# A change to a kernel

A Trainium2 kernel in raw Bass. Each change is traced through the code before it is run; then its result is given, and at the end why.

## The inputs

From the reference program:

~~~python
D_MODEL = 2048
BATCH = 1
SEQ = 256
DEPTH = 1
HEAD_DIM = 128
N_HEADS = D_MODEL // HEAD_DIM
MIX_W = N_HEADS * HEAD_DIM
A_HEADS = 3 * N_HEADS // 8
C_HEADS = N_HEADS // 4
B_HEADS = N_HEADS - A_HEADS - C_HEADS
A_W = A_HEADS * HEAD_DIM
B_W = B_HEADS * HEAD_DIM
C_W = C_HEADS * HEAD_DIM
DIL_PATTERNS = ((128, 1), (512, 4), (2048, 16))
BAND_BLK = 128
NSA_KV = 2
NSA_GROUP = B_HEADS // NSA_KV
KV_W = NSA_KV * HEAD_DIM
CMP_LEN = 32
CMP_STRIDE = 16
SLC_LEN = 64
SLC_TOPN = 8
NSA_WINDOW = 512
FORCE = 1e4
MOBA_BLK = 256
MOBA_TOPK = 3
GATHER_QBLK = 16
REL_BUCKETS = 32
REL_MAX_DIST = 1024
PEER_HEADS = 8
PEER_NKEYS = 128
PEER_EXPERTS = PEER_NKEYS * PEER_NKEYS
PEER_DQ = 256
PEER_TOPK = 16
PEER_TOKBLK = 128
PLE_DIM = 256
EPS = 1e-6
PROJ_SPLITS = (A_W, A_W, A_W, B_W, KV_W, KV_W, KV_W, KV_W, KV_W, KV_W, 3 * B_HEADS, C_W, C_W, C_W)
PROJ_COLS = sum(PROJ_SPLITS)
PROJ_BOUNDS = tuple(int(c) for c in np.cumsum(PROJ_SPLITS)[:-1])
_drawn_inputs = setup_inputs
def setup_inputs(seed: int = 0) -> dict:
    key = jax.random.key(seed)
    k = jax.random.split(key, 20)
    f32 = jnp.float32
    def nrm(kk, shape, scale):
        return jax.random.normal(kk, shape, f32) * scale
    return {
        'x': nrm(k[0], (BATCH, SEQ, D_MODEL), 1.0),
        'p': nrm(k[1], (DEPTH, BATCH, SEQ, PLE_DIM), 1.0),
        'ln_mix': 1.0 + nrm(k[2], (DEPTH, D_MODEL), 0.02),
        'w_in': nrm(k[3], (DEPTH, D_MODEL, PROJ_COLS), D_MODEL ** -0.5),
        'cmp_wk': nrm(k[4], (DEPTH, CMP_LEN, HEAD_DIM, HEAD_DIM), (CMP_LEN * HEAD_DIM) ** -0.5),
        'cmp_wv': nrm(k[5], (DEPTH, CMP_LEN, HEAD_DIM, HEAD_DIM), (CMP_LEN * HEAD_DIM) ** -0.5),
        'cmp_pos': nrm(k[6], (DEPTH, CMP_LEN, HEAD_DIM), 0.1),
        'out_norm': 1.0 + nrm(k[7], (DEPTH, MIX_W), 0.02),
        'w_out': nrm(k[8], (DEPTH, MIX_W, D_MODEL), MIX_W ** -0.5),
        'rel_bias': nrm(k[9], (REL_BUCKETS, N_HEADS), 0.5),
        'ln_ffn': 1.0 + nrm(k[10], (DEPTH, D_MODEL), 0.02),
        'peer_wq': nrm(k[11], (DEPTH, D_MODEL, PEER_HEADS * PEER_DQ), D_MODEL ** -0.5),
        'peer_keys': nrm(k[12], (DEPTH, PEER_HEADS, 2, PEER_NKEYS, PEER_DQ // 2), (PEER_DQ // 2) ** -0.5),
        'peer_u': nrm(k[13], (DEPTH, PEER_EXPERTS, D_MODEL), D_MODEL ** -0.5),
        'peer_v': nrm(k[14], (DEPTH, PEER_EXPERTS, D_MODEL), PEER_HEADS ** -0.5),
        'ln_ple': 1.0 + nrm(k[15], (DEPTH, D_MODEL), 0.02),
        'ple_gate': nrm(k[16], (DEPTH, D_MODEL, D_MODEL), D_MODEL ** -0.5),
        'ple_proj': nrm(k[17], (DEPTH, PLE_DIM, D_MODEL), PLE_DIM ** -0.5),
        'ln_final': 1.0 + nrm(k[18], (D_MODEL,), 0.02),
    }
def setup_inputs(seed=0):
    import zlib
    import numpy as np
    out = dict(_drawn_inputs(seed))
    spreads = {}
    factors = {'out_norm': 2.83, 'ln_ffn': 8.617, 'ln_ple': 64.0, 'ln_final': 8.126}
    for name, (base, spread) in spreads.items():
        noise = np.random.default_rng([zlib.crc32(name.encode()), seed]).standard_normal(out[name].shape)
        drawn = base * np.exp(spread * noise) if base else spread * noise
        out[name] = __import__('jax').numpy.asarray(drawn.astype(out[name].dtype))
    for name, factor in factors.items():
        out[name] = (out[name] * factor).astype(out[name].dtype)
    return out
~~~

## The kernel

This version passes the check below. Parts that the changes do not touch are left out, as marked.

~~~python
import math
import numpy as np
import concourse.bass as bass
from concourse import mybir
SEQ, D, HD = 256, 2048, 128
P = 128
TT = SEQ // P
KT = D // P
A_H, B_H, C_H, KV = 6, 6, 4, 2
NH = A_H + B_H + C_H
GROUP = B_H // KV
GATES = 3 * B_H
# ... lines 13 to 15 left out
PEER_H, NKEYS, TOPK = 8, 128, 16
# ... lines 17 to 36 left out
def accumulators():
    of_chunk, last_of_group, count = [], [], 0
# ... lines 39 to 57 left out
GRING = 8
SIDE, SIDE_FROM = 8, 4
SLOTS = PEER_H * TOPK
VBLK = 3
VGATH = 704
# ... lines 63 to 65 left out
VROWS = 8
VBODY = 8
TOKB = 4
RLEN = 384
def bias_table():
# ... lines 71 to 80 left out
    count = (dist <= 128).astype(int) + (dist % 4 == 0) + (dist % 16 == 0)
# ... lines 82 to 107 left out
        self.eng.nop(nofuse=True)
    def enter(self, turn, per_turn):
        self.before, self.per_turn = self.n, per_turn
# ... lines 111 to 114 left out
def build(nc, x, p, ln_mix, w_in, cmp_wk, cmp_wv, cmp_pos, out_norm, w_out, rel_bias, ln_ffn,
# ... lines 116 to 129 left out
    KB = 1024
# ... lines 131 to 157 left out
    scores = at("scores", 168 * KB, [P, TT * PEER_H, 2, NKEYS])
    keys = at("keys", 176 * KB, [P, 2 * PEER_H, HD])
# ... lines 160 to 168 left out
    HOTS = [2, 4]
    o_spread = [190 * KB, 160 * KB]
    tsl = [at("tsl0", 198 * KB, [P, 3, P]), at("tsl1", 201 * KB, [P, 3, P])]
    hots = [[at(f"hots_{t}_{b}", o_spread[t] + 4 * b * KB, [P, 2, TOKB, NKEYS]) for b in range(HOTS[t])] for t in range(TT)]
# ... lines 173 to 177 left out
    vrow = [at(f"vrow{r}", 16 * KB + 4 * VGATH * r, [P, VGATH]) for r in range(5)]
    vrow += [at(f"vrow{r}", 160 * KB + 8 * VDENSE + 4 * VGATH * (r - 5), [P, VGATH]) for r in (5, 6)]
# ... lines 180 to 208 left out
    ident = place("ident", [P, P])
# ... lines 210 to 213 left out
    vrow.append(at("vrow_last", cursor[0], [P, VGATH]))
    slot_idx = place("slot_idx", [P, 2, TT * SLOTS])
# ... lines 216 to 222 left out
    slot_row = place("slot_row", [P, TT * SLOTS], i32)
    slot_coef = place("slot_coef", [P, TT * SLOTS])
# ... lines 225 to 243 left out
    vidx = [place(f"vidx{r}", [P, TT, VBODY // 2], i32) for r in range(2)]
    assert base + cursor[0] <= nc.sbuf_usable_end, (base + cursor[0], nc.sbuf_usable_end)
    SPREAD_BANK = [6, 7, 0, 1]
    banks = nc.alloc_psum_tensor("banks", [P, 8, 512], fp32)
    bank = [banks[:, b, :] for b in range(8)]
    X_BANKS = [(4, 8), (0, 4)]
    iotap = bank[2][:, 0:NKEYS]
    v_blocks = [slice(sum(VCOLS[:b]), sum(VCOLS[:b + 1])) for b in range(VBLK)]
# ... lines 252 to 283 left out
    TURNS_BEFORE = {s: sum(TURNS[t] for t in stages[:n]) for n, s in enumerate(stages)}
# ... lines 285 to 297 left out
    routed, gate_exp = sem("expert_rows"), sem("gate_exp")
# ... lines 299 to 301 left out
    fetched = [sem(f"rows_fetched{r}") for r in range(GRING)]
    eaten = sem("rows_used")
    side_landed, side_made, side_dotted = sem("side_row_landed"), sem("side_products"), sem("side_dots")
    gelu_ready = sem("gelu_ready")
    tsl_mm, tsl_sb = [[sem(f"{n}{t}") for t in range(TT)] for n in ("slots_transposed", "slots_copied")]
# ... lines 307 to 313 left out
    vidx_ready, v_used = sem("vidx_ready"), sem("v_rows_used")
    U_FETCHES = [PEER_H * TT * TOPK // GRING] * GRING
    U_FETCHES[SIDE % GRING] -= TT * PEER_H - SIDE_FROM
    coef_ready, pp_out, pp_in, p_in = sem("coef_ready"), sem("pp_out"), sem("pp_in"), sem("p_in")
    pt2_mm, pt2_sb, pp_mm, pp_sb = sem("p_transposed"), sem("p_copied"), sem("pp_mm"), sem("pp_sb")
    ple_added, out_sem = sem("ple_added"), sem("out_written")
    fin_root, v_final, sums_added = sem("final_root"), sem("v_last_products"), sem("v_sums_added")
    sqrt_done = sem("final_root_taken")
# ... lines 322 to 327 stand in the diff
    CMP_PARTS = 4
    CALL_AT = {2 * AT_GROUP[VW // 2] + 2 + c: c for c in range(3 * B_H + A_H)}
    CALL_AT |= {2 * AT_GROUP[KCC // 2 + 1] + 1 + n: 3 * B_H + A_H + n for n in range(C_H)}
    IN_CHUNKS = 2 * NG["in"]
    SUM_X_AT, ROOT_X_AT = (4, 6), 4
    GATE_AT, GATE_TR_AT, CMP_AT, CMP_TR_AT = 5, 7, (12, 13, 15, 17), (18, 19)
    CMP_LOAD_AT = (8, 10, 12, 14)
    LAST_B, LAST_A = 2 * AT_GROUP[VW // 2] + 1 + 3 * B_H, 2 * AT_GROUP[VW // 2] + 1 + 3 * B_H + A_H
# ... lines 336 to 338 left out
    for c, call in enumerate(CALLS):
        if call[7]:
            HEAD_ORD[call[4]] = len(HEAD_ORD)
    LAST = {c: call[4] for c, call in enumerate(CALLS) if call[8]}
# ... lines 343 to 352 left out
    PEER_STEPS = TT * PEER_H
    def dots_through(s):
        return (SIDE_FROM * TOPK + (TOPK - 1) * (s - SIDE_FROM)) if not isinstance(s, int) or s >= SIDE_FROM else s * TOPK
    def slot_free(s, k):
        return (TOPK - 1) * (s - SIDE_FROM) + SIDE_FROM * TOPK - GRING + k + 1
    PAIRS = PEER_STEPS // 2
    HALF = PAIRS // TT
    SPREADS = P // TOKB
    PER_STEP = SPREADS // PEER_H
    PICK_AT = 13
    V_TURNS = NKEYS // VBODY
# ... lines 364 to 380 left out
    with block:
        @block.sync
        def _(sp):
# ... lines 384 to 391 left out
            def stream(stage, ngroups, after=None, between=None):
# ... lines 393 to 395 left out
                def turn(i, peeled, narrow=False):
                    for r in range(RING):
                        if not peeled:
# ... lines 399 to 402 left out
                        if stage == "gate" and not peeled:
                            sp.nop(nofuse=True)
                        if narrow:
                            sp.dma_start(raw[r][:, :, :], view[:, r % 2, :, bass.ds(col, CHUNK_C)])\
                                .then_inc(landed[r], 16)
                        else:
                            sp.dma_start(wide(raw[r]), wide_view[:, r, :, bass.ds(2 * i * CHUNK_C, 2 * CHUNK_C)])\
# ... lines 410 to 419 left out
            for n in range(IN_CHUNKS):
# ... lines 421 to 424 left out
                rows_ = slice(half * CHUNK_K * P, (half + 1) * CHUNK_K * P)
# ... lines 426 to 433 left out
                if n in CMP_LOAD_AT:
                    kv, part = divmod(CMP_LOAD_AT.index(n), 2)
                    ls = slice(part * CMP_LEN // 2, (part + 1) * CMP_LEN // 2)
# ... lines 437 to 472 left out
            sp.wait_ge(routed, PEER_STEPS)
            sp.wait_ge(spread_sb[0], SPREADS)
            vview = v_dense.rearrange("(c q) d -> q c d", q=P)
            def v_load(c, r):
                sp.dma_start(vraw[r % VRING][:, :], vview[:, bass.ds(c, 1), :]
                             .rearrange("q o d -> q (o d)")).then_inc(v_landed[r % VRING], 16)
            for c in range(VBODY):
# ... lines 480 to 482 left out
            with sp.Fori(1, V_TURNS) as i:
                for r in range(VBODY):
                    sp.wait_ge(v_lo_mm, VBODY * i + r - VRING + 1)
                    v_load(VBODY * i + r, r)
# ... lines 487 to 489 left out
            for tt in range(TT):
                for half in range(2):
                    cols = slice(half * D // 2, (half + 1) * D // 2)
# ... lines 493 to 496 left out
        def _(pool):
            pool.memset(ident[:, :], 0.0).then_inc(pool_step, 1)
# ... lines 499 to 503 left out
            pool.affine_select(out=ident[:, :], in_=ident[:, :], compare_op=ALU.not_equal, fill=1.0, base=0,
# ... lines 505 to 512 left out
            for n, g in enumerate((ln_ffn, ln_ple)):
# ... lines 514 to 524 left out
            for kv, unit in ((0, KC), (1, VC)):
                for g in range(KV):
                    a = pr[:, unit + g, :]
                    win = bass.AP(tensor=a.tensor, offset=a.offset, ap=[a.ap[0], [1, CMP_LEN], [CMP_STRIDE, NCMP]])
# ... lines 529 to 534 left out
            tile1 = bass.AP(tensor=rdram.tensor, offset=P - 1, ap=[shift, heads, [1, SEQ]])
            tile0 = bass.AP(tensor=rdram.tensor, offset=SEQ - 1, ap=[shift, heads, [1, P]])
# ... lines 537 to 555 left out
            def unpack(s):
                pool.wait_ge(chosen, 2 * (s + 1))
                pool.nop(nofuse=True)
# ... lines 559 to 570 left out
            def name_experts(s, b):
                slots = bass.ds(s * TOPK, TOPK)
# ... lines 573 to 577 left out
                ps.did(pool.tensor_copy(slot_idx[:, :, slots], picked[:, :, :]))
# ... lines 579 to 582 left out
                pool.tensor_copy(expert[b][:, :], bidxf[:, 1, :]).then_inc(routed, 1)
                ps.did(pool.tensor_copy(slot_row[:, slots], bidxf[:, 1, :]))
                ps.wait_apart()
                pool.wait_ge(routed, s + 1)
            PICK_STEPS = 11
            SIDE_AT, PIECES_AT = 10, (3, 4, 5, 6)
            PIECE = D // len(PIECES_AT)
            def side_fetch(s, b, row):
                pool.wait_ge(side_dotted, s - SIDE_FROM + 1)
                pool.nop(nofuse=True)
                pool.indirect_dma_start(row[:, :], None, peer_u[0],
                                        bass.IndirectOffsetOnAxis(ap=expert[b][:, SIDE:SIDE + 1], axis=0))\
                    .then_inc(side_landed, 16)
            def side_product(s, row, tt, n):
                if n == 0:
                    pool.wait_ge(side_landed, 16 * (s - SIDE_FROM + 1))
                    pool.nop(nofuse=True)
                cols = slice(n * PIECE, (n + 1) * PIECE)
                pool.tensor_tensor(row[:, cols], row[:, cols], xn[:, tt, cols], ALU.mult).then_inc(side_made, 1)
            def fetch(pairs, peeled, last=False, rings=2 * [late_rows], sides=2 * [None], before=None):
                for b in range(2):
                    s, ring, side = pairs * 2 + b, rings[b], sides[b]
                    if b == 1:
                        before = sides[0]
                    if not peeled and b == 0:
                        pool.nop(nofuse=True)
                    for k in range(TOPK):
                        slot = k % GRING
                        if before is not None and k in PIECES_AT:
                            side_product(s - 1, before[0], before[1], PIECES_AT.index(k))
                        if side is None or k != SIDE:
                            if peeled and b == 0:
# ... lines 615 to 618 left out
                            else:
                                if peeled and k < WQ_AHEAD:
                                    pool.wait_ge(mm_done["wq"], WQ_RING + WQ_AHEAD)
                                pool.wait_ge(eaten, s * TOPK + k - GRING + 1)
                            pool.nop(nofuse=True)
                            dst = ring[slot]
                            pool.indirect_dma_start(dst[:, :], None, peer_u[0],
                                                    bass.IndirectOffsetOnAxis(ap=expert[b][:, k:k + 1], axis=0))\
                                .then_inc(fetched[slot], 16)
# ... lines 628 to 636 left out
            pool.wait_ge(routed, 1)
# ... lines 638 to 644 left out
            fetch(3, False, rings=2 * [early_rows], sides=late_side, before=early_side[1])
            second_side = 2 * [(side_row, 1)]
            fetch(HALF, False, sides=second_side, before=late_side[1])
            with pool.Fori(HALF + 1, PAIRS - 1) as i:
                ps.enter(i - HALF - 1, 2 * PICK_STEPS)
                fetch(i, False, sides=second_side, before=second_side[1])
            ps.leave(PAIRS - 2 - HALF)
            fetch(PAIRS - 1, False, last=True, sides=second_side, before=second_side[1])
            for n in range(len(PIECES_AT)):
                side_product(PEER_STEPS - 1, side_row, 1, n)
            by_tile = slot_row[:, :].rearrange("p (t s) -> p t s", t=TT)
# ... lines 656 to 667 stand in the diff
                    if not first and j % TT == 0:
                        pool.wait_ge(v_used, TT * c0 + j + TT - VROWS)
                        pool.nop(nofuse=True)
                    pool.indirect_dma_start(vrow[j][:, :], None, v_gathered,
                                            bass.IndirectOffsetOnAxis(ap=idx[:, j % TT, j // TT:j // TT + 1], axis=0))\
# ... lines 673 to 678 stand in the diff
                pool.wait_ge(hot2_ready, q + 1)
                pool.nop(nofuse=True)
# ... lines 681 to 693 stand in the diff
            with pool.Fori(1, V_TURNS - 1) as i:
                v_fetch(i, 0)
                v_fetch(i, 1)
            v_fetch(V_TURNS - 1, 0, last=True)
            v_fetch(V_TURNS - 1, 1, last=True)
            pool.wait_ge(clo_ready, NKEYS)
            split_first_lo("gate")
            pool.wait_ge(gain_in, 48)
            for g in range(NG["gate"] - 1):
                pool.wait_ge(ple_added, g + 1)
                cols = slice(g * CHUNK_C, (g + 1) * CHUNK_C)
# ... lines 705 to 707 left out
        def _(act):
# ... lines 709 to 713 left out
            def half_high(c):
# ... lines 715 to 718 left out
                ks = slice(h * XK, (h + 1) * XK)
                act.copy(whi[n % 2][:, ks, :], raw[n][:, ks, :]).then_inc(hi_ready["in"], 1)
            def split_hi(stage, turn, r, peeled):
                act.wait_ge(landed[r], 16 * (TURNS_BEFORE[stage] + turn + 1))
                if not (peeled and r < 2):
                    act.wait_ge(mm_done[stage], RING * turn + r - 1)
                act.copy(whi[r % 2][:, :, :], raw[r][:, :, :]).then_inc(hi_ready[stage], 1)
            def run(stage, take, presplit=0, beside_first=None, beside=None, after_splits=None):
                def turn(i, peeled, last=False):
                    if not peeled or presplit < 1:
                        split_hi(stage, i, 0, peeled)
                    if not peeled and take:
                        take(2 * i - 1, 1)
                    if not peeled or presplit < 2:
                        split_hi(stage, i, 1, peeled)
                    if peeled and beside_first:
# ... lines 735 to 737 left out
                    split_hi(stage, i, 2, peeled)
                    if take:
                        take(2 * i, 0)
                    split_hi(stage, i, 3, peeled)
                turns = NG[stage] // 2
                turn(0, True)
                with act.Fori(1, turns - 1) as i:
# ... lines 745 to 751 left out
            act.copy(zsum[0][:, 0:1], ones[:, 0:1]).then_inc(side_dotted, 1)
# ... lines 753 to 764 left out
            def gate_weights_hi():
                act.wait_ge(wg_in, 16)
                act.copy(wghi[:, :, :], wg[:, :, :]).then_inc(gate_split, 1)
# ... lines 768 to 777 left out
            def copy_low_product(j):
# ... lines 779 to 782 left out
                act.copy(pr[:, unit, :], in_bank(j)[:, SEQ:2 * SEQ]).then_inc(low_copied, 1)
            def exps(c):
# ... lines 785 to 789 left out
                for tt, cols in ((0, slice(0, w0)), (1, slice(w0, w))):
                    act.activation(pb[c % 3][:, cols], sc[c % 2][:, cols], ACT.Exp, bias=negmax[c % 2][:, tt:tt + 1],
                                   accum_out=zsum[c % 2][:, tt:tt + 1]).then_inc(s_prob, 1)
            def copy_pt(c):
# ... lines 794 to 797 left out
                act.copy(pts[c % 2][0:rows_, 0:w], bank[4][0:rows_, 0:w]).then_inc(s_pts, 1)
            def head_out(c):
                h = LAST[c]
                act.wait_ge(s_pv, c + 1)
                act.copy(pr[:, Q_UNIT[h], :], bank[6 + HEAD_ORD[h] % 2][:, 0:SEQ]).then_inc(s_ot, 1)
# ... lines 803 to 811 left out
            def y_high(n):
# ... lines 813 to 815 left out
                act.copy(xthi[:, a:b, :], heads(n, Q_UNIT)).then_inc(y_hi, 1)
# ... lines 817 to 859 left out
            def row_squares(g):
# ... lines 861 to 863 left out
                cols = slice(g * CHUNK_C, (g + 1) * CHUNK_C)
# ... lines 865 to 867 left out
            def take_keys(n):
                act.wait_ge(kt_mm, n + 1)
                act.copy(keyst[:, 4 * n:4 * n + 4, :], bank[6 + n % 2][:, :].rearrange("p (a k) -> p a k", a=4))\
# ... lines 871 to 885 left out
            def take_queries(g):
# ... lines 887 to 889 left out
                act.copy(qt[:, g % 4, :, :], bank[g % 2][:, :].rearrange("p (u t) -> p u t", u=2)).then_inc(evac["wq"], 1)
            def take_scores(g):
                act.wait_ge(sc_mm, g + 1)
                for tt in range(TT):
                    act.activation(scores[:, tt * PEER_H + g, :, :],
                                   bank[2 + g % 2][:, 2 * tt * NKEYS:2 * (tt + 1) * NKEYS].rearrange("p (c k) -> p c k", c=2),
                                   ACT.Copy, scale=rstd[:, tt:tt + 1]).then_inc(sc_sb, 1)
            def route_exp(turn, b, peeled):
# ... lines 898 to 903 left out
            def step_scores(s):
                act.wait_ge(s1_read, 4 * s)
                act.copy(s1[:, :, :], scores[:, bass.ds(s, 1), :, :].rearrange("p o c k -> p (o c) k"))\
                    .then_inc(s1_ready, 1)
            def copy_x(tt):
                act.copy(xps[tt][:, :], xn[:, tt, :]).then_inc(x_copied, 1)
# ... lines 910 to 913 left out
            def side_dot(s, b, row):
                act.wait_ge(side_made, 4 * (s - SIDE_FROM + 1))
                act.activation(row[:, :], row[:, :], ACT.Copy, accum_out=dots[b][:, SIDE:SIDE + 1]).then_inc(side_dotted, 1)
            def gelu(turn, b, side=None):
                s = 2 * turn + b
                if side is not None:
                    side_dot(s, b, side)
                    act.wait_ge(side_dotted, s - SIDE_FROM + 2)
# ... lines 922 to 929 left out
            def first_tile_queries(g):
                act.wait_ge(first_queries, g + 1)
                act.copy(qt[:, g, :, 0:P], bank[g][:, 0:2 * P].rearrange("p (u t) -> p u t", u=2)).then_inc(first_sb, 1)
# ... lines 933 to 936 left out
            def second_tile_queries(g):
                act.wait_ge(mm_done["wq"], WQ_PER * (g + 1))
                act.copy(qt[:, g, :, P:SEQ], bank[3 - g][:, 0:2 * P].rearrange("p (u t) -> p u t", u=2))\
# ... lines 940 to 967 left out
            act.wait_ge(sc_sb, TT * PEER_H)
            step_scores(5)
            for k in range(PLE // P):
                act.wait_ge(pt2_mm, k + 1)
                act.copy(ptt[:, k, :], bank[2 + k][:, 0:SEQ]).then_inc(pt2_sb, 1)
            for n in range(8):
                act.wait_ge(pp_mm, n + 1)
                tt, cb = n // 4, n % 4
                act.copy(pp_made[:, tt, cb * 512:(cb + 1) * 512], bank[n % 2][:, :]).then_inc(pp_sb, 1)
# ... lines 977 to 981 left out
            def take_spread(tt, q, m):
                act.wait_ge(spread_mm[tt], q + 1)
                act.copy(spread[:, tt, :, bass.ds(TOKB * q, TOKB)].rearrange("p i t -> p t i"),
                         bank[SPREAD_BANK[m % HOTS[tt]]][:, :].rearrange("p (t i) -> p t i", t=TOKB)).then_inc(spread_sb[tt], 1)
            def tile0_hots(q, m, peeled):
                if not (peeled and m < 2):
                    act.wait_ge(spread_mm[0], q - 1)
                h = [hot1[0][m % 2], hot2[0][m % 2]]
                for c in range(2):
                    for a in range(TOKB):
                        act.activation(h[c][:, a, :], iota[:, :], ACT.Abs, scale=-1.0,
                                       bias=tsl[0][:, c, bass.ds(TOKB * q + a, 1)]).then_inc(hot_dist, 1)
                act.wait_ge(hot_dist, 2 * TOKB * (q + 1))
                act.activation(h[1][:, :, :], h[1][:, :, :], ACT.Relu, scale=-1.0, bias=ones[:, 0:1])\
                    .then_inc(hot_unit, 1)
                act.activation(h[0][:, :, :], h[0][:, :, :], ACT.Relu, scale=-1.0, bias=ones[:, 0:1])\
                    .then_inc(hot_ready, 1)
                act.wait_ge(hot_unit, q + 1)
                for a in range(TOKB):
                    act.activation(h[1][:, a, :], h[1][:, a, :], ACT.Copy,
# ... lines 1002 to 1007 stand in the diff
                        step_scores(2 * i + b + 2)
                    if spreading:
                        q = (2 * (i - HALF) + b) * PER_STEP
                        for m in range(PER_STEP):
                            tile0_hots(q + m, m, first and b == 0)
                            if m >= 1:
                                take_spread(0, q + m - 1, m - 1)
                        take_spread(0, q + PER_STEP - 1, PER_STEP - 1)
# ... lines 1016 to 1031 stand in the diff
            act.wait_ge(spread_sb[1], SPREADS)
            def v_halves(i, r, peeled=False):
                c = VBODY * i + r
                if not (peeled and r < 2):
                    act.wait_ge(v_lo_mm, c - 1)
                act.copy(chi[r % 2][:, :, :], spread[:, :, bass.ds(c, 1), :].rearrange("p a o t -> p a (o t)"))\
                    .then_inc(chi_ready, 1)
                act.wait_ge(v_landed[r % VRING], 16 * (VBODY // VRING * i + r // VRING + 1))
                if not (peeled and r < 2):
                    act.wait_ge(v_hi_mm, c - 1)
                act.copy(vhi[r % 2][:, :], vraw[r % VRING][:, :]).then_inc(vhi_ready, 1)
            for r in range(VBODY):
                v_halves(0, r, True)
            with act.Fori(1, V_TURNS) as i:
                for r in range(VBODY):
# ... lines 1047 to 1051 left out
            for n, blk in enumerate(T_BLOCKS):
# ... lines 1053 to 1058 left out
            act.wait_ge(v_used, TT * SLOTS)
# ... lines 1060 to 1066 left out
            def group_squares(group):
                cols = bass.ds(group * CHUNK_C, CHUNK_C)
                for tt in range(TT):
                    act.activation(squares[:, tt, cols], hres[:, tt, cols], ACT.Square,
                                   accum_out=ssqs[:, tt, bass.ds(group, 1)]).then_inc(ple_sq, 1)
            def sigmoid_out(group, parity):
                act.wait_ge(mm_done["gate"], products_for(group))
                first = isinstance(group, int) and group == 0
                if not first:
                    act.wait_ge(ple_added, group)
                for tt in range(TT):
                    cols = slice(tt * CHUNK_C, (tt + 1) * CHUNK_C)
                    act.activation(sig[parity][:, cols], group_sum("gate", group)[:, tt, :], ACT.Sigmoid, scale=rstd[:, tt:tt + 1])\
                        .then_inc(evac["gate"], 1)
                if not first:
# ... lines 1082 to 1090 left out
            for tt in range(TT):
                act.wait_ge(mm_done["gate"], 2 * NG["gate"] + tt)
                cols = slice(tt * CHUNK_C, (tt + 1) * CHUNK_C)
# ... lines 1094 to 1106 left out
        def _(dve):
            st = Steps(dve, dve_step)
            def norm_piece(name, b):
                tt, cols = b // 4, slice(b % 4 * 512, (b % 4 + 1) * 512)
# ... lines 1111 to 1118 left out
            def half_low(c):
                n, h = divmod(c, 2)
                dve.wait_ge(hi_ready["in"], c + 1)
                ks = slice(h * XK, (h + 1) * XK)
# ... lines 1123 to 1175 left out
            def biased(c):
# ... lines 1177 to 1180 left out
                if kind == "full":
                    w, w0 = RLEN, P
                    spans = [(slice(0, RLEN), bias[:, bh, :])]
                else:
                    w, w0 = NCMP0 + NCMP, NCMP0
                    spans = [(slice(0, w0), bias[:, bh, CMP_LEN - 1:P:CMP_STRIDE]),
                             (slice(w0, w), bias[:, bh, P + CMP_LEN - 1:RLEN:CMP_STRIDE])]
# ... lines 1188 to 1191 left out
                for tt, cols in ((0, slice(0, w0)), (1, slice(w0, w))):
# ... lines 1193 to 1317 left out
            def best_keys(s, peeled):
                dve.wait_ge(s1_ready, s + 1)
                if not peeled:
                    dve.wait_ge(unpacked, 2 * s)
                dve.nop(nofuse=True)
# ... lines 1323 to 1329 left out
            def all_keys(s):
                dve.wait_ge(s1_read, 4 * (s + 1))
                dve.nop(nofuse=True)
# ... lines 1333 to 1342 left out
            def best_pairs(s, peeled):
                st.wait_apart()
                if not peeled:
                    dve.wait_ge(gate_exp, s)
                    dve.nop(nofuse=True)
# ... lines 1348 to 1362 left out
            def tile1_hots(i, m, peeled):
                q = 4 * i + m
                if not peeled:
                    dve.wait_ge(spread_mm[1], q - 3)
                dve.tensor_tensor(hots[1][m][:, :, :, :], iotap[:, None, None, :].broadcast_to([P, 2, TOKB, NKEYS]),
                                  tsl[1][:, 0:2, bass.ds(TOKB * q, TOKB)][:, :, :, None]
                                  .broadcast_to([P, 2, TOKB, NKEYS]), ALU.is_equal).then_inc(hot2_ready, 1)
            def coefficients(s, b):
# ... lines 1371 to 1374 left out
                dve.scalar_tensor_tensor(out=slot_coef[:, bass.ds(s * TOPK, TOPK)], in0=gel[b][:, :],
                                         scalar=gsum[b][:, :], in1=gexp[b][:, :], op0=ALU.mult, op1=ALU.mult)\
                    .then_inc(coef_ready, 1)
            def peer_step(turn, b, tt, first=False, last=False, ring=late_rows):
                s = 2 * turn + b
                side = not isinstance(s, int) or s >= SIDE_FROM
                for k in range(TOPK):
                    if side and k == SIDE:
                        continue
                    before = s + SIDE_FROM if side and k % GRING == SIDE % GRING else s * (TOPK // GRING) + k // GRING
                    dve.wait_ge(fetched[k % GRING], (before + 1) * 16)
# ... lines 1386 to 1388 left out
                    if k == 4 and not first:
# ... lines 1390 to 1405 left out
            def name_first_experts():
# ... lines 1407 to 1421 left out
                dve.tensor_copy(expert[0][:, :], bidxf[:, 1, :]).then_inc(routed, 1)
                st.did(dve.tensor_copy(slot_idx[:, :, 0:TOPK], picked[:, :, :]))
                st.did(dve.tensor_copy(slot_row[:, 0:TOPK], bidxf[:, 1, :]))
                st.wait()
                dve.wait_ge(routed, 1)
# ... lines 1427 to 1447 left out
            peer_step(0, 0, 0, first=True, ring=step0_rows)
# ... lines 1449 to 1451 left out
            with dve.Fori(2, HALF) as i:
# ... lines 1453 to 1457 left out
            with dve.Fori(HALF, PAIRS - 1) as i:
# ... lines 1459 to 1464 left out
            coefficients(PEER_STEPS - 1, 1)
            dve.wait_ge(eaten, dots_through(PEER_STEPS))
            st.did(dve.tensor_copy(iotap[:, :], iota[:, :]))
            st.wait()
            dve.wait_ge(tsl_sb[1], 1)
            for m in range(4):
                tile1_hots(0, m, True)
            with dve.Fori(1, SPREADS // 4) as i:
                for m in range(4):
                    tile1_hots(i, m, False)
# ... lines 1475 to 1481 stand in the diff
                                         scalar=slot_coef[:, bass.ds(VBODY * i + r + tt * SLOTS, 1)],
                                         in1=hres[:, tt, 0:VGATH], op0=ALU.mult, op1=ALU.add).then_inc(v_used, 1)
            def v_lows(i, r, peeled=False):
                c = VBODY * i + r
                dve.wait_ge(chi_ready, c + 1)
                if not (peeled and r < 2):
                    dve.wait_ge(v_hi_mm, c - 1)
                dve.tensor_tensor(clo[r % 2][:, :, :], spread[:, :, bass.ds(c, 1), :].rearrange("p a o t -> p a (o t)"),
                                  chi[r % 2][:, :, :].bitcast(fp32), ALU.subtract).then_inc(clo_ready, 1)
                use_v_row(i, r, 0, peeled)
# ... lines 1492 to 1494 left out
                use_v_row(i, r, 1, peeled)
            for r in range(VBODY):
                v_lows(0, r, True)
            with dve.Fori(1, V_TURNS) as i:
                for r in range(VBODY):
# ... lines 1500 to 1507 left out
            for n, blk in enumerate(T_BLOCKS):
# ... lines 1509 to 1520 left out
            def add_ple(group, parity):
                dve.wait_ge(evac["gate"], TT * group + TT)
                cols = bass.ds(group * CHUNK_C, CHUNK_C)
# ... lines 1524 to 1547 left out
            tail = slice(last_g * CHUNK_C, D)
# ... lines 1549 to 1563 left out
            def scale_rows(tt):
# ... lines 1565 to 1567 left out
                early = slice(D // 2, D - CHUNK_C)
# ... lines 1569 to 1581 left out
        def _(pe):
            def wide_chunk(stage, i, r):
# ... lines 1584 to 1589 left out
                for k in range(CHUNK_K // 2):
                    kk = r * CHUNK_K // 2 + k
                    for u in range(TT):
                        cols = slice(u * P, (u + 1) * P)
# ... lines 1594 to 1596 left out
                        for n, (a, b) in enumerate(parts):
                            last = pe.matmul(dst, a, b, start=kk == 0 and n == 0, stop=kk == KT - 1 and n == 2)
                last.then_inc(mm_done[stage], 1)
            def chunk(stage, i, r):
# ... lines 1601 to 1604 left out
                for k in range(CHUNK_K):
                    kk = r % 2 * CHUNK_K + k
                    for u in range(2):
                        cols = slice(u * P, (u + 1) * P)
# ... lines 1609 to 1614 left out
                        for n, (a, b) in enumerate(parts):
# ... lines 1616 to 1621 left out
            def turn_rstd():
                pe.wait_ge(norm_done["mix"], 1)
                for tt in range(TT):
                    last = pe.transpose(bank[5][:, SEQ + tt * P:SEQ + (tt + 1) * P], rstdb[:, tt * P:(tt + 1) * P], ident[:, :])
                last.then_inc(rstd_tr, 1)
            def small_products():
                pe.wait_ge(const_ready, 4)
                pe.wait_ge(small_in, 112)
                pe.transpose(bank[6][:, 0:CMP_LEN], posn[:, :], ident[0:CMP_LEN, 0:CMP_LEN]).then_inc(small_tr, 1)
                pe.transpose(bank[6][:, CMP_LEN:CMP_LEN + NH], ongn[:, :], ident[0:NH, 0:NH]).then_inc(small_tr, 1)
                pe.transpose(bank[6][:, CMP_LEN + NH:CMP_LEN + NH + 2 * KT], gainn[:, :], ident[0:2 * KT, 0:2 * KT])\
# ... lines 1633 to 1755 left out
            def values(c):
                _, _, v, _, h, kind, _, first, final = CALLS[c]
# ... lines 1758 to 1763 left out
                if first and n >= 2:
                    pe.wait_ge(s_ot, n - 1)
                dst, pt = bank[6 + n % 2], pts[c % 2]
                if kind == "full":
                    pe.matmul(dst[:, 0:SEQ], pr[:, v, 0:P], pt[:, 0:SEQ], start=first, stop=False,
# ... lines 1769 to 1812 left out
            def transpose_rows(g):
# ... lines 1814 to 1816 left out
                for u in range(2):
                    k = 2 * g + u
                    for tt in range(TT):
                        last = pe.transpose(bank[2 + g % 2][:, u * SEQ + tt * P:u * SEQ + (tt + 1) * P],
                                            hres[:, tt, k * P:(k + 1) * P], ident[:, :])
# ... lines 1822 to 1834 left out
            for n in range(4):
                if n >= 2:
                    pe.wait_ge(kt_sb, n - 1)
                for a in range(4):
                    last = pe.transpose(bank[6 + n % 2][:, a * P:(a + 1) * P], keys[:, 4 * n + a, :], ident[:, :])
# ... lines 1840 to 1875 left out
            for g in range(2):
                for tt in range(TT):
# ... lines 1878 to 1880 left out
                    for r in range(WQ_PER):
                        if tt == 0:
                            queries_landed(g, r)
                        for k in range(WQ_K):
# ... lines 1885 to 1891 left out
                            last = queries(acc, WQ_PER * g + r, k, kk, slice(tt * P, (tt + 1) * P))
# ... lines 1893 to 1896 left out
            for g in range(2, NG["wq"]):
                for r in range(WQ_PER):
# ... lines 1899 to 1901 left out
                    for k in range(WQ_K):
                        if WQ_K * r + k == 4:
                            key_scores(g - 1)
                        last = queries(bank[g % 2], WQ_PER * g + r, k, WQ_K * r + k, slice(0, SEQ))
                    last.then_inc(mm_done["wq"], 1)
            key_scores(NG["wq"] - 1)
            pe.wait_ge(sc_sb, TT * PEER_H)
            pe.wait_ge(p_in, 16)
            for k in range(PLE // P):
                for tt in range(TT):
                    last = pe.transpose(bank[2 + k][:, tt * P:(tt + 1) * P], ptile[:, tt, k * P:(k + 1) * P], ident[:, :])
                last.then_inc(pt2_mm, 1)
            pe.wait_ge(pt2_sb, PLE // P)
            pe.wait_ge(pproj_in, 16 * PLE // P)
            for n in range(8):
                tt, cb = n // 4, n % 4
                if n >= 2:
                    pe.wait_ge(pp_sb, n - 1)
                for k in range(PLE // P):
# ... lines 1921 to 1932 stand in the diff
                    pe.wait_ge(hot_ready, (TOKB + 1) * (q + 1))
                else:
                    pe.wait_ge(hot2_ready, q + 1)
                    pe.wait_ge(weighted, q + 1)
                if not peeled:
                    pe.wait_ge(spread_sb[tt], q + 1 - HOTS[tt])
                for a in range(TOKB):
# ... lines 1940 to 1952 stand in the diff
                c = VBODY * i + r
                pe.wait_ge(vhi_ready, c + 1)
                for x in (chi[r % 2], clo[r % 2]):
                    if x is clo[r % 2]:
                        pe.wait_ge(clo_ready, c + 1)
                    for tt in range(TT):
                        for b in range(VBLK):
                            dst, cols = v_block(tt, b)
                            last = pe.matmul(dst, x[:, tt, :], vhi[r % 2][:, cols], start=first and x is chi[0],
# ... lines 1962 to 1970 left out
            pe.wait_ge(spread_sb[1], SPREADS)
            for r in range(VBODY):
                v_products(0, r, first=r == 0)
            with pe.Fori(1, V_TURNS - 1) as i:
                for r in range(VBODY):
                    v_products(i, r)
            for r in range(VBODY - 1):
# ... lines 1978 to 1981 left out
            r = VBODY - 1
            for b in range(VBLK):
                for tt in range(TT):
                    dst, cols = v_block(tt, b)
                    for n, (x, v) in enumerate(((chi, vhi[r % 2]), (clo, vhi[r % 2]), (chi, vlo[r % VRING]))):
# ... lines 1987 to 1989 left out
            for n, blk in enumerate(T_BLOCKS):
                if n == 0:
                    pe.wait_ge(v_used, TT * SLOTS)
# ... lines 1993 to 1996 left out
                for j in range(2):
                    for u in range(2):
                        k = 4 * blk + 2 * j + u
                        for tt in range(TT):
                            last = pe.transpose(bank[T_BANKS[n % 2][j]][:, u * SEQ + tt * P:u * SEQ + (tt + 1) * P],
                                                hres[:, tt, k * P:(k + 1) * P], ident[:, :])
# ... lines 2003 to 2022 left out
def packed_in(w):
# ... lines 2024 to 2032 left out
    return np.stack(chunks, axis=1)
def kernel(**inputs):
# ... lines 2035 to 2044 left out
    wq = inputs["peer_wq"][0].reshape(WQ_PER, WQ_K, P, PEER_H, CHUNK_C).transpose(2, 3, 0, 1, 4)\
        .reshape(P, PEER_H * WQ_PER, WQ_K, CHUNK_C)
# ... lines 2047 to 2058 left out
~~~

## The check

Each version is built for the chip and then run in the instruction-level simulator with its race detector on. The run must end, and the outputs must be finite and agree with the reference within bounds. A version can fail by a data race, a semaphore race, a deadlock, NaN or inf, wrong values, a read of memory that it has not written, or a refusal by the build. The simulator fills memory that was never written with NaN and refuses most reads of bytes that still belong to an earlier tile. The race detector takes semaphore waits and drains, with what follows from them, as order. Queue order serves between TensorE's matmuls and transposes, except in the row-tile case below; on another engine it does not order a compute instruction's write after an earlier compute instruction's read, whatever the distance. It also counts as data races, when nothing orders them, two engines on one PSUM bank and 32-partition quadrant, reads included; two matmuls from different row tiles of one tiling mode into one bank and quadrant; and two Pool instructions in which different Q7 cores both read or both write the same 16 partitions, the cores being counted from each operand's start partition. A wait on an engine's compute instruction covers its earlier compute instructions. Most reads of SBUF or PSUM bytes last written under another tensor's name are refused, padding included.

## Change 1, to the kernel above

~~~diff
--- before.py
+++ after.py
@@ -322,6 +322,7 @@
     ple_sq, gained, fin_done = sem("ple_squares"), sem("gain_applied"), [sem(f"final_half{h}") for h in range(2)]
     T_BLOCKS = (0, 1, 2, 3)
     FIRST_OVER_HOTS = (5, 6, 7)
+    V_EARLY = 5
     T_BANKS = [(6, 7), (2, 5)]
     CALLS = calls()
     NC_ = len(CALLS)
@@ -656,12 +657,21 @@
             def v_index(i, half):
                 pool.tensor_copy(vidx[half][:, :, :], by_tile[:, :, bass.ds(VBODY * i + half * VBODY // 2, VBODY // 2)])\
                     .then_inc(vidx_ready, 1)
+            def v_fetch_early():
+                v_index(0, 0)
+                pool.wait_ge(side_made, len(PIECES_AT) * (PEER_STEPS - SIDE_FROM))
+                pool.wait_ge(vidx_ready, 1)
+                pool.nop(nofuse=True)
+                for j in range(V_EARLY):
+                    pool.indirect_dma_start(vrow[j][:, :], None, v_gathered,
+                                            bass.IndirectOffsetOnAxis(ap=vidx[0][:, j % TT, j // TT:j // TT + 1], axis=0))\
+                        .then_inc(side_landed, 16)
             def v_fetch(i, half, first=False, last=False):
                 idx, count = vidx[half], VBODY // 2
                 c0 = VBODY * i + half * count
                 pool.wait_ge(vidx_ready, 2 * i + half + 1)
                 pool.nop(nofuse=True)
-                for j in range(TT * count):
+                for j in range(V_EARLY if first else 0, TT * count):
                     if first and j in FIRST_OVER_HOTS:
                         pool.wait_ge(hot2_ready, SPREADS)
                         pool.wait_ge(spread_sb[1], SPREADS)
@@ -673,6 +683,7 @@
                         .then_inc(fetched[j], 16)
                     if j == VROWS - TT and not (last and half == 1):
                         v_index(i + half, 1 - half)
+            v_fetch_early()
             pool.wait_ge(eaten, dots_through(PEER_STEPS))
             def weigh_hots(i, m):
                 q = 4 * i + m
@@ -681,13 +692,12 @@
                 pool.tensor_tensor(hot2[1][m][:, :, :], hot2[1][m][:, :, :],
                                    tsl[1][:, 2, bass.ds(TOKB * q, TOKB)][:, :, None].broadcast_to([P, TOKB, NKEYS]),
                                    ALU.mult).then_inc(weighted, 1)
-            pool.wait_ge(tsl_sb[1], 1)
+            pool.wait_ge(tsl_sb[1], 2)
             for m in range(4):
                 weigh_hots(0, m)
             with pool.Fori(1, SPREADS // 4) as i:
                 for m in range(4):
                     weigh_hots(i, m)
-            v_index(0, 0)
             pool.wait_ge(side_dotted, PEER_STEPS - SIDE_FROM + 1)
             v_fetch(0, 0, first=True)
             v_fetch(0, 1)
@@ -1002,6 +1012,8 @@
                                    scale=tsl[0][:, 2, bass.ds(TOKB * q + a, 1)]).then_inc(hot_ready, 1)
             def peer(i, spreading, last, first=False):
                 for b in range(2):
+                    if last and b == 1:
+                        take_keys_of_slots(1)
                     if b == 0 or not last:
                         route_exp(i + b, 1 - b, False)
                     if not last:
@@ -1016,16 +1028,21 @@
                     gelu(i, b, side=rows[7] if isinstance(i, int) and i == 2 else side_row)
             for i in range(2, HALF):
                 peer(i, False, False)
-            act.wait_ge(tsl_mm[0], 1)
-            act.copy(tsl[0][:, :, :], bank[5][:, 0:3 * P].rearrange("p (a t) -> p a t", a=3)).then_inc(tsl_sb[0], 1)
+            def take_keys_of_slots(tt):
+                act.wait_ge(tsl_mm[tt], 2 if tt == 0 else 1)
+                act.copy(tsl[tt][:, 0:2, :], bank[5][:, 0:2 * P].rearrange("p (a t) -> p a t", a=2)).then_inc(tsl_sb[tt], 1)
+            def take_coefs_of_slots(tt):
+                act.wait_ge(tsl_mm[tt], 2)
+                act.copy(tsl[tt][:, 2, :], bank[5][:, 2 * P:3 * P]).then_inc(tsl_sb[tt], 1)
+            take_keys_of_slots(0)
+            take_coefs_of_slots(0)
             act.wait_ge(pp_out, 16)
-            act.wait_ge(tsl_sb[0], 1)
+            act.wait_ge(tsl_sb[0], 2)
             peer(HALF, True, False, first=True)
             with act.Fori(HALF + 1, PAIRS - 1) as i:
                 peer(i, True, False)
             peer(PAIRS - 1, True, True)
-            act.wait_ge(tsl_mm[1], 1)
-            act.copy(tsl[1][:, :, :], bank[5][:, 0:3 * P].rearrange("p (a t) -> p a t", a=3)).then_inc(tsl_sb[1], 1)
+            take_coefs_of_slots(1)
             with act.Fori(0, SPREADS // 4) as i:
                 for m in range(4):
                     take_spread(1, 4 * i + m, m)
@@ -1475,7 +1492,11 @@
             dve.wait_ge(spread_sb[1], SPREADS)
             def use_v_row(i, r, tt, peeled):
                 n = TT * r + tt
-                dve.wait_ge(fetched[n % VROWS], 16 * (U_FETCHES[n % VROWS] + TT * VBODY // VROWS * i + n // VROWS + 1))
+                if peeled and n < V_EARLY:
+                    dve.wait_ge(side_landed, 16 * (PEER_STEPS - SIDE_FROM + V_EARLY))
+                else:
+                    before = U_FETCHES[n % VROWS] - (n % VROWS < V_EARLY)
+                    dve.wait_ge(fetched[n % VROWS], 16 * (before + TT * VBODY // VROWS * i + n // VROWS + 1))
                 if not (peeled and r == 0):
                     dve.wait_ge(v_used, TT * VBODY * i + n - TT + 1)
                 dve.scalar_tensor_tensor(out=hres[:, tt, 0:VGATH], in0=vrow[n % VROWS][:, :],
@@ -1921,12 +1942,15 @@
                     last = pe.matmul(bank[n % 2][:, :], ptt[:, k, tt * P:(tt + 1) * P],
                                      pproj[k][:, cb * 512:(cb + 1) * 512], start=k == 0, stop=k == PLE // P - 1)
                 last.then_inc(pp_mm, 1)
-            def transpose_slots(tt):
+            def transpose_keys(tt):
+                pe.wait_ge(routed, (tt + 1) * PEER_H)
+                for a in range(2):
+                    last = pe.transpose(bank[5][:, a * P:(a + 1) * P], slot_idx[:, a, tt * SLOTS:(tt + 1) * SLOTS], ident[:, :])
+                last.then_inc(tsl_mm[tt], 1)
+            def transpose_coefs(tt):
                 pe.wait_ge(coef_ready, (tt + 1) * PEER_H)
-                cols = slice(tt * SLOTS, (tt + 1) * SLOTS)
-                for a, src in enumerate((slot_idx[:, 0, cols], slot_idx[:, 1, cols], slot_coef[:, cols])):
-                    last = pe.transpose(bank[5][:, a * P:(a + 1) * P], src, ident[:, :])
-                last.then_inc(tsl_mm[tt], 1)
+                pe.transpose(bank[5][:, 2 * P:3 * P], slot_coef[:, tt * SLOTS:(tt + 1) * SLOTS], ident[:, :])\
+                    .then_inc(tsl_mm[tt], 1)
             def spread_group(tt, i, m, peeled):
                 q = HOTS[tt] * i + m
                 if tt == 0:
@@ -1940,13 +1964,25 @@
                     last = pe.matmul(bank[SPREAD_BANK[m]][:, a * P:(a + 1) * P], hot2[tt][m][:, a, :],
                                      hot1[tt][m][:, a, :], start=True, stop=True)
                 last.then_inc(spread_mm[tt], 1)
-            for tt in range(TT):
-                transpose_slots(tt)
-                for m in range(HOTS[tt]):
-                    spread_group(tt, 0, m, True)
-                with pe.Fori(1, SPREADS // HOTS[tt]) as i:
-                    for m in range(HOTS[tt]):
-                        spread_group(tt, i, m, False)
+            pe.wait_ge(coef_ready, PEER_H)
+            transpose_keys(0)
+            transpose_coefs(0)
+            for m in range(HOTS[0]):
+                spread_group(0, 0, m, True)
+            with pe.Fori(1, (SPREADS - PER_STEP) // HOTS[0]) as i:
+                for m in range(HOTS[0]):
+                    spread_group(0, i, m, False)
+            transpose_keys(1)
+            for i in range((SPREADS - PER_STEP) // HOTS[0], SPREADS // HOTS[0]):
+                for m in range(HOTS[0]):
+                    spread_group(0, i, m, False)
+            pe.wait_ge(tsl_sb[1], 1)
+            transpose_coefs(1)
+            for m in range(HOTS[1]):
+                spread_group(1, 0, m, True)
+            with pe.Fori(1, SPREADS // HOTS[1]) as i:
+                for m in range(HOTS[1]):
+                    spread_group(1, i, m, False)
             def v_block(tt, b):
                 return bank[tt * VBLK + VBLK - 1 - b][:, 0:VCOLS[b]], v_blocks[b]
             def v_products(i, r, first=False):
~~~

### Trace

1. Hunks in order.
 - `V_EARLY = 5` is new.
 - Pool: new `v_fetch_early`, which writes `vidx[0]`, gathers into `vrow[0..4]` and increments `side_landed`. The first `v_fetch` starts at j=5, and the old `v_index(0, 0)` goes.
 - Pool: the wait before `weigh_hots` becomes `tsl_sb[1]` >= 2.
 - ACT: `take_keys_of_slots(1)` moves into `peer` at the last b=1. The copy of bank 5 to `tsl` splits into columns 0:256 and 256:384, with two increments of `tsl_sb`.
 - DVE: `use_v_row` takes new thresholds on `side_landed` and `fetched`.
 - PE: the three transposes split in two. Tile 1's key transpose goes between groups 27 and 28 of tile 0's spread, and it waits on `routed`.

2. Is the index ready for the early gather? `v_index(0, 0)` reads slots 0..3 of each tile from `slot_row`. Tile 0's were written by DVE in `name_first_experts`. Pool has since passed `pool.wait_ge(eaten, s * TOPK + k - GRING + 1)` for steps 1 to 3, which later DVE instructions meet. Tile 1's belong to step 8 and were written by Pool under `ps.did`. `ps.wait_apart()` follows in each `name_experts`, through step 15. The body of the `Steps` class is left out, but seven further steps pass in between. `vidx_ready` >= 1 then stands between the copy and the DMA.

3. What lies under `vrow[0..4]`? They start at 16 KB, with 4*704 = 2816 bytes each, so they end 14080 bytes further on. The allocations below them are left out. The wait chosen is `side_made` >= 4*(16-4) = 48, the count of every `side_product`, and that product reads `xn`. This fits an `xn` of 16 KB in that place.
 The other printed reader of `xn` is ACT's `copy_x`. It fills `xps`, and DVE's products need those copies before `eaten` reaches the values Pool waited on. Should a ring row or `side_row` lie there instead, the dropped order after `eaten` and `side_dotted` would matter. No printed line places one there, so this remains a residual risk.

4. Can `side_landed` be met by a wrong mix? Side fetches are steps 4..15, twelve of them, making 192. The last `side_product` waits 16*12 = 192 before `side_made` reaches 48, so no early gather can increment before that. The early gathers add 80. DVE waits 16*(12+5) = 272, the full total, so partial completions of several DMAs cannot satisfy it early.

5. Counts on `fetched`. Slot 0 has U = 32-12 = 20 U fetches, and slots 1..7 have 32. For n=8 in the peeled turn, `before` is 19, and 19+0+1+1 = 21 asks for one gather after the 20. That gather is `v_fetch(0, 1)` j=0, the first V gather on that slot.
 For n=5 the threshold is 32+0+0+1 = 33, met by j=5 of the first `v_fetch`. For i=1, n=0: 19+2+0+1 = 22, the second V gather on slot 0. For i=15, n=8: 19+30+1+1 = 51, against 20 plus the 31 gathers made by 32 half turns less the early one. All agree.
 Reuse: `v_fetch(0, 1)` at j=0 waits `v_used` >= 8+0+2-8 = 2, which means rows 0 and 1 are consumed. `v_index(0, 1)` at j=6 is still inside range(5, 8).

6. Does the step of tile 1's keys deadlock? PER_STEP = 32/8 = 4, so PE runs q = 0..27 first: two peeled, then i = 1..13. ACT in `peer(7)` b=0 makes hots 24..27 and takes spreads through 27 before reaching b=1, so PE's waits `spread_sb[0]` >= q-1 are met.
 PE then waits `routed` >= 16. The name for step 15 needs ACT's `route_exp(7, 0)`, issued in `peer(6)` at b=1. ACT's `gelu(7, 0)` comes at the end of b=0 and waits `side_made` 44, made in Pool's b=1 pass of step 15. Some lines of `fetch` are left out, but that pass gathers through `expert[1]`, the output that carries `routed` 16. So `routed` is at 16 before ACT reaches `tsl_mm[1]` >= 1.
 Hots 28..31 come after that copy, and PE asks for them only after its transposes. The chain runs forward.

7. Is `slot_idx` complete at `routed` >= 16? In `name_experts` the `slot_idx` copy precedes the `expert` copy that increments `routed`, on the same engine, and a wait covers earlier instructions. DVE's step 0 has the opposite order: `routed` first, `slot_idx` after. Tile 0 is guarded by `pe.wait_ge(coef_ready, PEER_H)` before `transpose_keys(0)`, and those coefficients follow the copy on DVE. Tile 1 has no DVE-written slots.

8. Bank 5. `X_BANKS` gives tile 0 banks 4..7 and tile 1 banks 0..3, so DVE's tile 1 reads leave bank 5 alone. Key transposes for tile 1 overwrite what ACT read for tile 0. PE has already waited on `hot_ready`, incremented by ACT after both copies of `tsl[0]`.
 The coefficient transpose for tile 1 shares the bank with ACT's key copy, and `pe.wait_ge(tsl_sb[1], 1)` precedes it. ACT's second copy waits `tsl_mm[1]` >= 2. Transposes overwrite, so cleared written-bits for columns 0:256 harm nothing. Tile 0's copies wait for 2, with both transposes done.

9. DVE's wait `tsl_sb[1]` >= 1 now covers less of ACT. Does `tile1_hots`, writing 160..176 KB, lose an order against ACT's last half step? `coefficients(PEER_STEPS - 1, 1)` comes before it on DVE and uses `gel` from `gelu(7, 1)`, the last thing in that half step, after `take_spread(0, 31)`. Its wait line is left out, but the value consumed is that one.
 DVE reads `tsl[1][:, 0:2]` while ACT may write `tsl[1][:, 2]`: disjoint bytes. Pool reads column 2 after `tsl_sb[1]` >= 2.

10. Banks 6, 7, 0 and 1 for tile 1's spread: `transpose_coefs(1)` waits `coef_ready` >= 16, hence after `gelu(7, 1)`, ACT's last reads of banks 6 and 7 and DVE's tile 1 products. The removed transpose had the same wait, and it still stands before the first tile 1 group.

11. `tsl[1]` at 201 KB (1536 bytes) is written half a step earlier than before. `hots[0]` ends at 198 KB and `tsl[0]` at 199.5 KB, and `scores` ends at 184 KB. No printed offset puts another tensor on 201 KB, but `vrow_last` and `slot_idx` go by a cursor whose start is left out, as are other places. The operands are fp32 PE transposes of SBUF to PSUM and ACT copies of PSUM to SBUF, both legal.

12. Weighing: every counted threshold, wait cycle and bank closes. The riskiest new access is the gather into `vrow[0..4]` ahead of the `eaten` and `side_dotted` waits. `pool.wait_ge(side_made, len(PIECES_AT) * (PEER_STEPS - SIDE_FROM))` closes it if `xn` is what lies there, as the printed lines suggest. The lesser risk is an unseen tenant at 201 KB. The forecast is a pass; a miss would most likely be a data race in one of those two places.

Verdict before the run: it passes the check (chance of passing: 80 in 100).

### Result

The version passed the check. It also gave the right result on a Trainium2 chip.

## Why change 1 passed

A near version failed with a data race:

~~~text
PsumBankConflict: PSUM bank conflict (core 0): PE WRITE(banks) and the earlier DVE READ(banks) both use PSUM bank 5, partitions 0-31, and nothing orders them: the earlier instruction is DVE instruction #676 and engine PE is only synchronized with DVE instructions through #674.
[cut]
~~~

From that version to this one:

~~~diff
--- before.py
+++ after.py
@@ -1030,5 +1030,5 @@
                 peer(i, False, False)
             def take_keys_of_slots(tt):
-                act.wait_ge(tsl_mm[tt], 1)
+                act.wait_ge(tsl_mm[tt], 2 if tt == 0 else 1)
                 act.copy(tsl[tt][:, 0:2, :], bank[5][:, 0:2 * P].rearrange("p (a t) -> p a t", a=2)).then_inc(tsl_sb[tt], 1)
             def take_coefs_of_slots(tt):
@@ -1965,4 +1965,5 @@
                                      hot1[tt][m][:, a, :], start=True, stop=True)
                 last.then_inc(spread_mm[tt], 1)
+            pe.wait_ge(coef_ready, PEER_H)
             transpose_keys(0)
             transpose_coefs(0)
@@ -1976,4 +1977,5 @@
                 for m in range(HOTS[0]):
                     spread_group(0, i, m, False)
+            pe.wait_ge(tsl_sb[1], 1)
             transpose_coefs(1)
             for m in range(HOTS[1]):
~~~

The tightest place is PSUM bank 5. `X_BANKS` starts with `(4, 8)`, so tile 0's `x` occupies banks 4 to 7, and DVE's tile 0 products read bank 5. `transpose_keys(0)` writes that same bank.

Its own wait, `pe.wait_ge(routed, (tt + 1) * PEER_H)`, is met at 8, once experts are named. That is before DVE has finished the tile's products. The added `pe.wait_ge(coef_ready, PEER_H)` asks for eight `coefficients` results. DVE issues the eighth after the dots of step 7, and by the check's rule a wait on an engine's compute instruction covers its earlier compute instructions. The removed `transpose_slots` began with that `coef_ready` wait, which ordered all three transposes.

The near version called `transpose_keys(0)` without it. Its message reports a PE write against DVE read #676 in bank 5, partitions 0-31, with PE synchronized with DVE only through #674. The DVE read is likely a tile 0 product; the message gives only its id.

The deciding rule in the check is that two engines may not use one bank and 32-partition quadrant when nothing orders them; the Trainium skill's PSUM page says that they may not do so at the same time. `transpose_keys(1)` may go ahead of `coef_ready` 16 because tile 1's `x` lies in banks 0 to 3.

The trace in hindsight. The counts recompute: 48, 192 and 272 for the side row, 21, 33, 22 and 51 on `fetched`, and q = 0..27 before tile 1's keys.

The gap is in steps 7 and 8. Step 7 quotes `pe.wait_ge(coef_ready, PEER_H)` only to protect `slot_idx`. Step 8 clears DVE's tile 1 reads of bank 5 and never sets DVE's tile 0 reads against `transpose_keys(0)`, the conflict the near version met.

Steps 3, 6, 9 and 11 leaned on left-out lines: the tenant at 16 KB, the order inside `fetch`, the wait in `coefficients`, the tenant at 201 KB. The pass settles those doubts for the simulator; the chip result reported is a correct output.

To carry over. When a block of transposes into a shared PSUM bank is split and one part gets an earlier wait, check that the new wait still follows every other engine's last read of that bank, including readers of its previous contents.
